# A change to a kernel

A Trainium2 kernel in raw Bass. Each change is traced through the code before it is run; then its result is given, and at the end why.

## The inputs

From the reference program:

~~~python
D_MODEL = 1024
BATCH = 1
SEQ = 256
DEPTH = 2
N_EVEN = (DEPTH + 1) // 2
N_ODD = DEPTH // 2
RMS_EPS = 1e-6
DA_HEADS = 4
DA_HEAD_DIM = 64
DA_V_DIM = 2 * DA_HEAD_DIM
DA_QK_WIDTH = 2 * DA_HEADS * DA_HEAD_DIM
DA_V_WIDTH = DA_HEADS * DA_V_DIM
Q_BLOCK = 128
ROPE_THETA = 500000.0
ROT_DIM = DA_HEAD_DIM // 4
SUBLN_EPS = 1e-5
SC_WIDTH = 512
SC_GROUPS = 8
SC_KERNEL = 3
EVEN_IN_WIDTH = 2 * DA_QK_WIDTH + DA_V_WIDTH + 3 * SC_WIDTH
EVEN_MIX_WIDTH = DA_V_WIDTH + SC_WIDTH
DN_HEADS = 8
DN_HEAD_DIM = 128
DN_WIDTH = DN_HEADS * DN_HEAD_DIM
DN_CONV = 4
DN_CHUNK = 64
ODD_IN_WIDTH = 4 * DN_WIDTH + 2 * DN_HEADS
D_FF = 3584
N_EXPERTS = 8
TOP_K = 2
EXPERT_D_FF = 3584
MOE_BLOCK = 256
PLE_DIM = 256
kernel_name = "hybrid_diffattn_shortconv_gdn_moe_trunk"
~~~

The reference program's inputs, by name, type and shape:

~~~text
x: float32 [1, 256, 1024]
p: float32 [2, 1, 256, 256]
positions: int32 [1, 256]
ln_mix: float32 [2, 1024]
ln_ffn: float32 [2, 1024]
ln_ple: float32 [2, 1024]
ln_final: float32 [1024]
w_in_even: float32 [1, 1024, 3072]
w_out_even: float32 [1, 1024, 1024]
lam_q1: float32 [1, 64]
lam_k1: float32 [1, 64]
lam_q2: float32 [1, 64]
lam_k2: float32 [1, 64]
subln_gain: float32 [1, 128]
conv_w_short: float32 [1, 3, 512]
w_in_odd: float32 [1, 1024, 4112]
conv_w_qkv: float32 [1, 4, 3072]
a_log: float32 [1, 8]
dt_bias: float32 [1, 8]
onorm_gain: float32 [1, 128]
w_out_odd: float32 [1, 1024, 1024]
w1_dense: float32 [1, 1024, 3584]
w3_dense: float32 [1, 1024, 3584]
w2_dense: float32 [1, 3584, 1024]
w_router: float32 [1, 1024, 8]
w1_moe: float32 [1, 8, 1024, 3584]
w3_moe: float32 [1, 8, 1024, 3584]
w2_moe: float32 [1, 8, 3584, 1024]
w_ple_gate: float32 [2, 1024, 1024]
w_ple_proj: float32 [2, 256, 1024]
~~~

## The kernel

This version passes the check below. Parts that the changes do not touch are left out, as marked.

~~~python
import math
from contextlib import ExitStack
import numpy as np
import concourse.bass as bass
from concourse import mybir
F32 = mybir.dt.float32
F32R = mybir.dt.float32r
I32 = mybir.dt.int32
ALU = mybir.AluOpType
ACT = mybir.ActivationFunctionType
AX = mybir.AxisListType.X
P = 128
SEQ = 256
D = 1024
NT = SEQ // P
KC = D // P
# ... lines 17 to 29 left out
FF = 3584
FJ = FF // 512
NE = 8
MAX_OVER = 3
HALF_FJ = 2 * FJ
PIECE = 2048
# ... lines 36 to 41 stand in the diff
ROWS_IN = 16 * 7
SMALL_IN = 16 * 11
LEVELS = 7
C_ID, C_UP, C_ONE, C_IOTA, C_LEV = 0, 128, 256, 384, 512
# ... lines 46 to 53 left out
P_PROJ_E = P_MLP + 3 * HALF_FJ
P_GATE_E = P_PROJ_E + 2
P_QKV_O = P_GATE_E + 4
P_Z = P_QKV_O + 12
# ... lines 58 to 64 stand in the diff
    c[:, C_ID:C_ID + P] = np.eye(P)
    c[:, C_UP:C_UP + P] = i[:, None] <= i[None, :]
    c[:, C_ONE:C_ONE + P] = 1.0
# ... lines 68 to 78 left out
def up_down_order(steps):
    order = [(0, 0), (1, 0)]
    for j in range(1, steps):
        order += [(0, j), (1, j), (2, j - 1)]
# ... lines 83 to 89 stand in the diff
    with ctx:
        def sb(name, shape, dt=F32):
            return ctx.enter_context(nc.sbuf_tensor(name, shape, dt))
        def sem(name):
            return ctx.enter_context(nc.semaphore(name))
        raw = sb("raw", [P, RAW, PIECE])
        w_hi = sb("w_hi", [P, SPLIT, PIECE], F32R)
        w_lo = sb("w_lo", [P, SPLIT, PIECE], F32R)
        with ExitStack() as place:
            x_hi, x_lo = (place.enter_context(nc.sbuf_tensor(x, [P, KC * SEQ], F32R)) for x in ("x_hi", "x_lo"))
        second_hi = sb("second_hi", [P, KC * SEQ])
        second_lo = sb("second_lo", [P, KC * SEQ])
        h = sb("h", [P, NT, D])
        hn = sb("hn", [P, NT, D])
# ... lines 104 to 140 left out
        bec = sb("bec", [P, NT, HEADS_D])
        ealog = sb("ealog", [P, HEADS_D])
        l2n = yneg[:, :, :].rearrange("p t (q n) -> p t q n", q=2).rearrange("p t q n -> p q t n")
# ... lines 144 to 153 stand in the diff
        xs_hi, xs_lo = by_chunk(x_hi), by_chunk(x_lo)
        ident = con[:, C_ID:C_ID + P]
        upper = con[:, C_UP:C_UP + P]
        ones = con[:, C_ONE:C_ONE + P]
        iota = con[:, C_IOTA:C_IOTA + P]
# ... lines 159 to 167 left out
            def take(self, *dims, dt=F32):
                self.n += 1
                size = int(np.prod(dims))
                v = self.held.enter_context(nc.sbuf_tensor(f"{self.name}{self.n}", [P, size], dt))[:, :]
                if len(dims) == 1:
                    return v
                names = "abcd"[:len(dims)]
                return v.rearrange(f"p ({' '.join(names)}) -> p {' '.join(names)}",
                                   **dict(zip(names[1:], dims[1:])))
            def close(self):
                self.held.close()
        G_MIX, G_FFN, G_PLE, G_SUB, G_ON, G_CW = 0, 16, 32, 48, 49, 50
        GAIN_AT = [G_MIX, G_FFN, G_PLE, G_MIX + KC, G_FFN + KC, G_PLE + KC]
        ar = Area("even")
# ... lines 182 to 203 left out
        ar = Area("ff")
        sil = ar.take(2, 512)
        gated = ar.take(2, 512)
        g_hi = ar.take(2, 512, dt=F32R)
        g_lo = ar.take(2, 512, dt=F32R)
        sgm = hn
        ptmp = ar.take(2, 512)
        p_tok = ar.take(NT, PLE)
        p_hi = ar.take(2, SEQ, dt=F32R)
# ... lines 213 to 226 stand in the diff
        r_eq = ar.take(NT, NE * NE)
        r_rank = ar.take(NT, NE)
# ... lines 229 to 236 left out
        r_ov = ar.take(NE)
        r_w = ar.take(NE * NE)
        r_ord = ar.take(NE)
# ... lines 240 to 245 stand in the diff
        PADW = DN_TAPS - 1 + SEQ
        upo_flat = ar.take(2 * 4 * PADW)
        upo = upo_flat.rearrange("p (a b c) -> p a b c", a=2, b=4)
        def and_in(first, x, at, names, **dims):
            return first, x[:, at:at + HEADS_D * P].rearrange(names, **dims)
        LT = and_in(ar.take(HEADS_D, P), second_hi, 0, "p (h s) -> p h s", h=HEADS_D)
        X = and_in(ar.take(HEADS_D, P), second_hi, 1024, "p (h s) -> p h s", h=HEADS_D)
# ... lines 253 to 260 left out
        ktok = upo_flat[:, 0:NT * D].rearrange("p (t h d) -> p t h d", **by_tok)
# ... lines 262 to 268 left out
        raw_in = [sem(f"raw_in{i}") for i in range(RAW)]
        hi_rdy, lo_rdy = sem("hi_rdy"), sem("lo_rdy")
        piece_used = sem("piece_used")
# ... lines 272 to 310 left out
        m_sel, m_xg_ps, m_xhi, m_xlo, m_sT_ps, m_sT = (sem(x) for x in (
            "m_sel", "m_xg_ps", "m_xhi", "m_xlo", "m_sT_ps", "m_sT"))
        m_silu, m_gated, m_gTps, m_ghi, m_glo, m_ysb, m_sc, m_add = (sem(x) for x in (
            "m_silu", "m_gated", "m_gTps", "m_ghi", "m_glo", "m_ysb", "m_sc", "m_add"))
        gffn_in, m_hn, m_hhi, m_hlo, m_y0, m_yhi = (sem(x) for x in ("gffn_in", "m_hn", "m_hhi", "m_hlo", "m_y0", "m_yhi"))
        f_out = sem("f_out")
# ... lines 317 to 322 stand in the diff
            return w.rearrange("(k p) n -> p k n", p=P)[:, :, j * SEQ:(j + 1) * SEQ]
        def part_rows(w, j):
            return w.rearrange("(k p) n -> p k n", p=P)[:, 2 * j:2 * j + 2, :]
        def split_of(n, width):
            return tuple(w[:, n % SPLIT, :].rearrange("p (k n) -> p k n", n=width) for w in (w_hi, w_lo))
# ... lines 328 to 344 left out
        def _(sp):
            def put(n, src):
                dst = raw[:, n % RAW, 0:src.shape[1] * src.shape[2]].rearrange("p (k n) -> p k n", n=src.shape[2])
                sp.dma_start(dst, src).then_inc(raw_in[n % RAW], 16)
# ... lines 349 to 369 left out
            assert 16 * len(rows) == ROWS_IN
            sp.dma_start(h[:, 0, :], x_v[:, 0, :]).then_inc(x_in[0], 16)
            sp.dma_start(h[:, 1, :], x_v[:, 1, :]).then_inc(x_in[1], 16)
            sp.dma_start(con[:, 0:P], a["con"][:, 0:P]).then_inc(id_in, 16)
            for dst, src in rows:
                sp.dma_start(dst, src).then_inc(rows_in, 16)
            for n, src in enumerate(static):
                if n == 3:
                    for dst, at in small:
                        sp.dma_start(dst, at, allow_slow_non_contiguous=True).then_inc(small_in, 16)
                if n >= RAW:
# ... lines 381 to 387 stand in the diff
                    w = w[:, :, 4 * part:4 * part + 4, j * 512:(j + 1) * 512]
# ... lines 389 to 406 stand in the diff
                sp.wait_ge(f_out, t + 1)
                sp.dma_start(out_v[:, t, :], hn[:, t, :]).then_inc(out_done, 16)
            sp.wait_ge(out_done, 16 * NT)
        @block.tensor
        def _(pe):
            def split_wait(n):
                pe.wait_ge(lo_rdy, n + 1)
# ... lines 414 to 421 left out
            def tokens_out(banks, x, n, half, tiles=NT, norm=None):
                wh, wl = split_of(n, 512)
                for t in range(tiles):
                    for k in range(4):
                        if t == 0:
                            first(norm, 4 * half + k)
                        xk = tuple(v[:, 4 * half + k, t * P:(t + 1) * P] for v in x)
                        last = product(ps[:, banks[t], :], xk, (wh[:, k, :], wl[:, k, :]),
                                       half == 0 and k == 0, half == 1 and k == 3)
                last.then_inc(piece_used, 1)
            def channels_out(bank, n, norm=None):
                wh, wl = split_of(n, SEQ)
# ... lines 434 to 440 left out
                last.then_inc(piece_used, 1)
# ... lines 442 to 445 left out
            def turn(bank, src, done):
                for c in range(4):
                    last = pe.transpose(ps[:, bank, c * P:(c + 1) * P], src[:, c * P:(c + 1) * P], ident)
                last.then_inc(done, 1)
            def norm_x(n):
                for t in range(NT):
                    pe.wait_ge(n_hn, NT * n + t + 1)
                    for k in range(KC):
                        at = (k % 2) * SEQ + t * P
# ... lines 455 to 460 left out
            pe.transpose(ps[:, 4, 128:224], rows2[0:96, :], ident[0:96, 0:96]).then_inc(st_ps, 1)
# ... lines 462 to 471 left out
            for b in range(4):
                for c in (2 * b, 2 * b + 1):
                    for t in range(NT):
                        at = (c % 2) * SEQ + t * P
# ... lines 476 to 496 left out
            for hd in range(HEADS_A):
# ... lines 498 to 500 left out
                for kt in range(NT):
                    for t in range(NT):
                        at = kt * SEQ + t * P
# ... lines 504 to 519 left out
            for b in range(2):
                for hd in (2 * b, 2 * b + 1):
                    for t in range(NT):
                        at = (hd % 2) * SEQ + t * P
# ... lines 524 to 541 left out
            for s in range(HALF_FJ):
# ... lines 543 to 550 left out
                wh, wl = split_of(n, D)
                for c in range(2):
                    for t in range(NT):
                        at = c * SEQ + t * P
                        for half in range(2):
                            cut = slice(half * 512, (half + 1) * 512)
# ... lines 557 to 561 left out
            def embed(i, wait_piece, wait_h=None):
                pe.wait_ge(pT_lo, i + 1)
                for c in range(2):
                    wait_piece(c)
                    wh, wl = (w[:, (P_PROJ_E * (1 - i) + c) % SPLIT, 0:D] for w in (w_hi, w_lo))
                    for j in range(2):
                        if c == 0 and j == 1 and wait_h is not None:
                            wait_h()
                        cut = slice(j * 512, (j + 1) * 512)
                        for t in range(NT):
                            tok = slice(t * P, (t + 1) * P)
                            last = product(ps[:, 2 * j + t, :], (p_hi[:, c, tok], p_lo[:, c, tok]),
                                           (wh[:, cut], wl[:, cut]), c == 0, c == 1)
                    last.then_inc(piece_used, 1)
                norm_x(2 + 3 * i)
                pe.wait_ge(n_lo, KC * (2 + 3 * i) + 2)
                for j in range(2):
                    for half in range(2):
                        wait_piece(2 + 2 * j + half)
                        tokens_out((4 + 2 * j, 5 + 2 * j), (xs_hi, xs_lo), P_GATE_E * (1 - i) + 2 * i + 2 * j + half,
                                   half, norm=2 + 3 * i if j == 0 else None)
# ... lines 583 to 585 left out
            def small_product(norm, bank, width, wh, wl, done):
                for t in range(NT):
                    for k in range(KC):
                        if t == 0:
                            first(norm, k)
                        tok = slice(t * P, (t + 1) * P)
# ... lines 592 to 595 left out
            def l2_sum(g):
                pe.wait_ge(l2_sq, g + 1)
                squares = bt[0][:, g % 2].rearrange("p a b -> p (a b)")
                for c in range(2):
                    for t in range(NT):
                        at = t * 8 + (2 * g + c) % 8
# ... lines 602 to 653 left out
            for t in range(NT):
                tok = slice(t * P, (t + 1) * P)
# ... lines 656 to 659 left out
                for g in range(2):
# ... lines 661 to 668 left out
                    for c in range(4):
                        last = pe.matmul(head_cols(2 + g, c), beta[:, t, 4 * g + c:4 * g + c + 1].broadcast_to([P, P]),
                                         ident, start=True, stop=True)
# ... lines 672 to 767 left out
            for t in range(NT):
                pe.wait_ge(od_nrm, t + 1)
                for hd in range(HEADS_D):
                    at = (hd % 2) * SEQ + t * P
                    last = pe.transpose(ps[:, hd // 2, at:at + P], AT[:, t, hd, :], ident)
# ... lines 773 to 781 left out
            pe.matmul(ps[:, 5, NE:2 * NE], ones, r_m[:, 0, :], start=True, stop=False)
            pe.matmul(ps[:, 5, NE:2 * NE], upper, r_m[:, 1, :], start=False, stop=True)
# ... lines 784 to 801 stand in the diff
                        pe.matmul(ps[:, 2 + 4 * t + half, :], selT[:, tok], y_hi[:, cut], start=True, stop=False)
                        pe.matmul(ps[:, 2 + 4 * t + half, :], selT[:, tok], y_lo[:, cut],
                                  start=False, stop=True).then_inc(m_sc, 1)
            pe.wait_ge(m_hlo, NT)
# ... lines 806 to 845 stand in the diff
                            for c in range(2):
# ... lines 847 to 863 stand in the diff
            def link(ins):
                count[0] += 1
                ins.then_inc(act_link, 1)
                act.wait_ge(act_link, count[0])
            def split(n, used, landed):
                act.wait_ge(raw_in[n % RAW], landed)
                if used is not None:
                    act.wait_ge(piece_used, used)
                act.activation(w_hi[:, n % SPLIT, :], raw[:, n % RAW, :], ACT.Copy).then_inc(hi_rdy, 1)
            ahead = [0]
            def splits(upto):
                while ahead[0] <= upto:
                    n = ahead[0]
                    if n in (P_PROJ_E, P_PROJ_E + 1):
                        act.wait_ge(raw_in[n % RAW], 16 * (n // RAW + 1))
                        act.wait_ge(piece_used, n - SPLIT + 1)
                        act.activation(w_hi[:, n % SPLIT, 0:D], raw[:, n % RAW, 0:D], ACT.Copy).then_inc(hi_rdy, 1)
# ... lines 881 to 885 left out
            def norm_std(n, h_wait):
                load_table(ACT.Sqrt)
                for t in range(NT):
                    h_wait(t)
                    link(act.activation(hn[:, t, :], h[:, t, :], ACT.Square, accum_out=ssq[:, n, t:t + 1]))
                    act.activation(std[:, n, t:t + 1], ssq[:, n, t:t + 1], ACT.Sqrt, scale=1.0 / D,
                                   bias=eps6[:, 0:1]).then_inc(n_std, 1)
            def h_is(n):
                return lambda t: act.wait_ge(h_ready, H_AT[n][t])
            def norm_hi(n):
                for k in range(KC):
                    act.wait_ge(n_ps, 4 * n + k // 2 + 1)
                    act.activation(xs_hi[:, k, :], ps[:, N_BANK[n] + k // 2, (k % 2) * SEQ:(k % 2 + 1) * SEQ], ACT.Copy,
                                   scale=gT[:, GAIN_AT[n] + k:GAIN_AT[n] + k + 1]).then_inc(n_hi, 1)
            act.wait_ge(eps_set, 1)
            norm_std(0, lambda t: act.wait_ge(x_in[t], 16))
# ... lines 902 to 909 left out
            for n in range(2):
                splits(P_QKV_E + 2 * n + 3)
                act.wait_ge(piece_used, P_QKV_E + 2 * n + 2)
                for t in range(NT):
                    act.activation(qk[:, t, n * 512:(n + 1) * 512], ps[:, 4 + 2 * n + t, :], ACT.Copy).then_inc(qkv_sb, 1)
            splits(P_QKV_E + 7)
            act.wait_ge(piece_used, P_QKV_E + 6)
            for t in range(NT):
                act.activation(vt[:, t, :], ps[:, t, :], ACT.Copy).then_inc(v_sb, 1)
            act.wait_ge(small_in, SMALL_IN)
            act.activation(wba_hi[:, :, :], wba[:, :, :], ACT.Copy).then_inc(small_hi, 1)
# ... lines 921 to 975 left out
            def embed(i, pieces, used):
                norm_hi(2 + 3 * i)
                for j in range(2):
                    pieces(5 + 2 * j)
                    load_table(ACT.Sigmoid)
                    used(2 * j + 4)
                    for t in range(NT):
                        act.activation(sgm[:, t, j * 512:(j + 1) * 512], ps[:, 4 + 2 * j + t, :], ACT.Sigmoid).then_inc(sgm_sb, 1)
# ... lines 984 to 1062 left out
            for t in range(NT):
                for g in range(2):
                    act.wait_ge(x1_ps, 2 * t + g + 1)
                    act.activation(X[t][:, 4 * g:4 * g + 4, :], out_of(2 * t + g), ACT.Copy).then_inc(x1_sb, 1)
            for l in range(1, LEVELS):
                for t in range(NT):
                    for g in range(2):
                        act.wait_ge(p_ps, at_level(l, t, g))
                        act.activation(pm[t][:, g], out_of(2 * t + g), ACT.Copy).then_inc(p_sb, 1)
            for g in range(2):
                act.wait_ge(u_ps, g + 1)
                act.activation(un[0][:, 4 * g:4 * g + 4, :], out_of(g), ACT.Copy).then_inc(u_sb, 1)
            for g in range(2):
                act.wait_ge(w_ps, g + 1)
                act.activation(nwT[:, 4 * g:4 * g + 4, :], out_of(6 + g), ACT.Copy, scale=-1.0).then_inc(w_sb, 1)
            for g in range(2):
                act.wait_ge(s_ps, g + 1)
                act.activation(S1[:, 4 * g:4 * g + 4, :], out_of(4 + g), ACT.Copy).then_inc(s_sb, 1)
# ... lines 1081 to 1085 left out
            for g in range(2):
                act.wait_ge(u_ps, 2 + g + 1)
                act.activation(un[1][:, 4 * g:4 * g + 4, :], out_of(6 + g), ACT.Copy).then_inc(u_sb, 1)
# ... lines 1089 to 1092 left out
            for b in range(4):
                act.wait_ge(odT_ps, b + 1)
                act.activation(xs_hi[:, 2 * b:2 * b + 2, :], ps[:, b, :].rearrange("p (c s) -> p c s", c=2), ACT.Copy,
                               scale=gT[:, G_ON:G_ON + 1]).then_inc(odT_hi, 1)
            splits(P_OUT_O + 5)
            norm_std(4, h_is(4))
            splits(P_MOE + 2)
            act.dma_start(p_tok[:, :, :], a["p"][1, 0].rearrange("(t p) d -> p t d", p=P)).then_inc(p_in, 16)
            act.dma_start(gfin[:, :], a["ln_final"].unsqueeze(0).broadcast_to([P, D])).then_inc(gfin_in, 16)
            act.dma_start(gffn[:, :], a["ln_ffn"][1:2, :].broadcast_to([P, D])).then_inc(gffn_in, 16)
            norm_hi(4)
            for t in range(NT):
                act.wait_ge(m_hn, t + 1)
                act.activation(hn_hi[:, t, :], hn[:, t, :], ACT.Copy).then_inc(m_hhi, 1)
            act.wait_ge(lg_max, 1)
            for t in range(NT):
# ... lines 1109 to 1169 stand in the diff
            for l in range(LEVELS):
                for t in range(NT):
                    for g in range(2):
# ... lines 1173 to 1183 left out
        def _(dve):
            count = [0]
            def link(ins):
                count[0] += 1
                ins.then_inc(dve_link, 1)
                dve.wait_ge(dve_link, count[0])
            def split(n, hi_count, width=PIECE):
                dve.wait_ge(hi_rdy, hi_count)
                dve.tensor_tensor(w_lo[:, n % SPLIT, 0:width], raw[:, n % RAW, 0:width],
                                  w_hi[:, n % SPLIT, 0:width].bitcast(F32), ALU.subtract).then_inc(lo_rdy, 1)
# ... lines 1194 to 1207 left out
            def norm_lo(n):
                for k in range(KC):
                    dve.wait_ge(n_hi, KC * n + 2 * (k // 2) + 2)
                    dve.scalar_tensor_tensor(xs_lo[:, k, :], ps[:, N_BANK[n] + k // 2, (k % 2) * SEQ:(k % 2 + 1) * SEQ],
                                             gT[:, GAIN_AT[n] + k:GAIN_AT[n] + k + 1], xs_hi[:, k, :].bitcast(F32),
                                             ALU.mult, ALU.subtract).then_inc(n_lo, 1)
# ... lines 1214 to 1376 left out
            def embed(i, pieces, used):
                norm_lo(2 + 3 * i)
                pieces(5)
                for j in range(2):
                    for t in range(NT):
                        dve.wait_ge(sgm_sb, 4 * i + 2 * j + t + 1)
                        link(dve.tensor_tensor(ptmp[:, t, :], sgm[:, t, j * 512:(j + 1) * 512],
                                               ps[:, 2 * j + t, :], ALU.mult))
                        add_h(t, j, ptmp[:, t, :]).then_inc(h_ready, 1)
                    if j == 0:
                        pieces(7)
# ... lines 1388 to 1477 left out
            for t in range(NT):
# ... lines 1479 to 1488 left out
                for g in range(2):
                    dve.wait_ge(bt_rdy, u + g + 1)
                    dve.tensor_tensor(XT[:, t, 4 * g:4 * g + 4, :], over(ident, 4), bt[t][:, g], ALU.subtract).then_inc(x1_rdy, 1)
            dve.wait_ge(k_sb, 4)
            for l in range(1, LEVELS):
                for t in range(NT):
                    if l == LEVELS - 1:
                        dve.wait_ge(p_ps, at_level(l, t, 1))
                        scale = dcy[:, 0, 1, :] if t == 0 else bec[:, 1, :]
                        dve.tensor_tensor(kbe[t], ktok[:, t], along(scale, P), ALU.mult).then_inc(ksc_rdy, 1)
                    for g in range(2):
# ... lines 1500 to 1508 left out
                        dve.tensor_tensor(XT[:, t, heads, :], XT[:, t, heads, :], out_of(6 + g),
                                          ALU.subtract).then_inc(x_sb, 1)
# ... lines 1511 to 1524 left out
            for b in range(4):
                dve.wait_ge(odT_hi, b + 1)
                dve.scalar_tensor_tensor(xs_lo[:, 2 * b:2 * b + 2, :], ps[:, b, :].rearrange("p (c s) -> p c s", c=2),
                                         gT[:, G_ON:G_ON + 1], xs_hi[:, 2 * b:2 * b + 2, :].bitcast(F32),
                                         ALU.mult, ALU.subtract).then_inc(odT_lo, 1)
            link(dve.memset(zero, 0.0))
            dve.tensor_copy(y_hi, zero.broadcast_to([P, D]))
            dve.tensor_copy(selT, zero.broadcast_to([P, SEQ]))
            dve.tensor_copy(y_lo, zero.broadcast_to([P, D])).then_inc(m_ysb, 2)
            for j in range(2):
                splits(P_OUT_O + 2 * j + 3)
                dve.wait_ge(piece_used, P_OUT_O + 2 * j + 2)
# ... lines 1537 to 1551 stand in the diff
            norm_lo(4)
            dve.wait_ge(gffn_in, 16)
            for t in range(NT):
                dve.tensor_tensor(hn[:, t, :], hn[:, t, :], gffn, ALU.mult).then_inc(m_hn, 1)
            for t in range(NT):
                dve.wait_ge(m_hhi, t + 1)
                dve.tensor_tensor(hn_lo[:, t, :], hn[:, t, :], hn_hi[:, t, :].bitcast(F32), ALU.subtract).then_inc(m_hlo, 1)
            dve.wait_ge(lg_ps, 1)
            link(dve.tensor_copy(r_l, ps[:, 4, 0:NT * NE].rearrange("p (t e) -> p t e", t=NT)))
            link(dve.tensor_reduce(r_mx, r_l, AX, ALU.max))
            dve.tensor_scalar(r_nmx, r_mx, -1.0, None, ALU.mult).then_inc(lg_max, 1)
            for t in range(NT):
                other, own = over(r_l[:, t, :], NE), along(r_l[:, t, :], NE)
                dve.tensor_tensor(r_gt[:, t, :].rearrange("p (e f) -> p e f", e=NE), other, own, ALU.is_gt)
                last = dve.tensor_tensor(r_eq[:, t, :].rearrange("p (e f) -> p e f", e=NE), other, own, ALU.is_equal)
# ... lines 1567 to 1586 left out
            link(dve.tensor_tensor(w3, con[:, C_LOW:C_LOW + NE * NE].rearrange("p (e f) -> p e f", e=NE),
                                   over(r_ov, NE), ALU.mult))
            link(dve.tensor_reduce(r_ord, w3, AX, ALU.add))
            for i in range(MAX_OVER):
                last = dve.tensor_scalar(r_sl[:, i, :], r_ord, float(i), None, ALU.is_equal)
            link(last)
            link(dve.tensor_tensor(r_sl, r_sl, over(r_ov, MAX_OVER), ALU.mult))
            for t in range(NT):
                last = dve.tensor_tensor(r_t[:, t], r_sl, over(r_im[:, t, :], MAX_OVER), ALU.mult)
            link(last)
            link(dve.tensor_reduce(posb[:, :, NE:NE + MAX_OVER], r_t, AX, ALU.add))
            link(dve.tensor_scalar(posb[:, :, NE:NE + MAX_OVER], posb[:, :, NE:NE + MAX_OVER], -1.0 - P, None, ALU.add))
            for t in range(NT):
                last = dve.tensor_tensor(r_t[:, t], r_sl, over(gateb[:, t, 0:NE], MAX_OVER), ALU.mult)
            link(last)
            link(dve.tensor_reduce(gateb[:, :, NE:NE + MAX_OVER], r_t, AX, ALU.add))
            tokens_lo(0)
# ... lines 1604 to 1662 stand in the diff
                link(dve.reciprocal(rstd[:, 6, t:t + 1], std[:, 6, t:t + 1]))
                dve.scalar_tensor_tensor(hn[:, t, :], h[:, t, :], rstd[:, 6, t:t + 1], gfin, ALU.mult, ALU.mult).then_inc(f_out, 1)
# ... lines 1665 to 1681 left out
~~~

## The check

Each version is built for the chip and then run in the instruction-level simulator with its race detector on. The run must end, and the outputs must be finite and agree with the reference within bounds. A version can fail by a data race, a semaphore race, a deadlock, NaN or inf, wrong values, a read of memory that it has not written, or a refusal by the build. The simulator fills memory that was never written with NaN and refuses most reads of bytes that still belong to an earlier tile. The race detector takes semaphore waits and drains, with what follows from them, as order. Queue order serves between TensorE's matmuls and transposes, except in the row-tile case below; on another engine it does not order a compute instruction's write after an earlier compute instruction's read, whatever the distance. It also counts as data races, when nothing orders them, two engines on one PSUM bank and 32-partition quadrant, reads included; two matmuls from different row tiles of one tiling mode into one bank and quadrant; and two Pool instructions in which different Q7 cores both read or both write the same 16 partitions, the cores being counted from each operand's start partition. A wait on an engine's compute instruction covers its earlier compute instructions. Most reads of SBUF or PSUM bytes last written under another tensor's name are refused, padding included.

## Change 1, to the kernel above

~~~diff
--- before.py
+++ after.py
@@ -36,6 +36,8 @@
 RAW = 6
 SPLIT = 3
 PER_BLOCK = 6 * FJ
+STEPS = 2 * FJ
+PER_PAIR = 2 * PER_BLOCK
 PLE = 256
 NEG = -1.0e30
 TWO_PI = (6.28125, 0.0019350051879882812, 2 * math.pi - 6.28125 - 0.0019350051879882812)
@@ -58,7 +60,7 @@
 P_OUT_O = P_Z + 4
 P_MOE = P_OUT_O + 4
 for ring in (RAW, SPLIT):
-    assert P_MOE % ring == 0 and PER_BLOCK % ring == 0
+    assert P_MOE % ring == 0 and PER_PAIR % ring == 0
 def shape_constants():
     c = np.zeros((P, C_W), np.float32)
     i = np.arange(P)
@@ -83,7 +85,7 @@
     return order + [(2, steps - 1)]
 MLP_ORDER = up_down_order(HALF_FJ)
 MLP_AT = {key: P_MLP + i for i, key in enumerate(MLP_ORDER)}
-MOE_ORDER = [(m, j, part) for m, j in up_down_order(FJ) for part in range(2)]
+MOE_ORDER = [(m, s, part) for m, s in up_down_order(STEPS) for part in range(2)]
 MOE_AT = {key: i for i, key in enumerate(MOE_ORDER)}
 def trunk(nc, a, out):
     ctx = ExitStack()
@@ -144,10 +146,7 @@
         l2f = ba[:, :, :].rearrange("p t (q n) -> p t q n", q=2).rearrange("p t q n -> p q t n")
         zero = eps5[:, 2:3]
         table = eps5[:, 1:2]
-        NBC = NE + MAX_OVER + 1
-        posb = sb("posb", [P, NT, NBC])
-        gateb = sb("gateb", [P, NT, NBC])
-        blk_i = sb("blk_i", [P, 16], I32)
+        NBC = NE + MAX_OVER + 3
         ps = ctx.enter_context(nc.psum_tensor("ps", [P, 8, 512], F32))
         def by_chunk(x, n=SEQ):
             return x[:, 0:KC * n].rearrange("p (k s) -> p k s", k=KC)
@@ -213,14 +212,14 @@
         p_lo = ar.take(2, SEQ, dt=F32R)
         gfin = ar.take(D)
         gffn = ar.take(D)
-        xg_hi, xg_lo = by_chunk(x_hi, P), by_chunk(x_lo, P)
+        xg_hi, xg_lo = xs_hi, xs_lo
         hn_hi = ar.take(NT, D, dt=F32R)
         hn_lo = ar.take(NT, D, dt=F32R)
         y_hi = ar.take(D, dt=F32R)
         y_lo = ar.take(D, dt=F32R)
-        sel = ar.take(NT, P, dt=F32R)
+        sel = ar.take(NT, 2 * P, dt=F32R)
         selT = ar.take(SEQ, dt=F32R)
-        gsel = ar.take(NT)
+        gsel = ar.take(2, NT)
         gslot = ar.take(1)
         r_l = ar.take(NT, NE)
         r_gt = ar.take(NT, NE * NE)
@@ -240,6 +239,9 @@
         r_sl = ar.take(MAX_OVER, NE)
         r_t = ar.take(NT, MAX_OVER, NE)
         blk_f = ar.take(16)
+        posb = ar.take(NT, NBC)
+        gateb = ar.take(NT, NBC)
+        blk_i = ar.take(16, dt=I32)
         ar.close()
         ar = Area("odd")
         qkvT = ar.take(QKV_CHUNKS, SEQ)
@@ -317,6 +319,7 @@
         H_AT = {1: (3, 4), 2: (6, 8), 3: (11, 12), 4: (15, 16), 6: (19, 20)}
         H_MOE = (3, 4)
         N_BANK = (0, 4, 4, 4, 0, 4)
+        G_BANK = (6, 7, 2, 3)
         def part_k(w, j, half):
             return w.rearrange("(k p) n -> p k n", p=P)[:, 4 * half:4 * half + 4, j * 512:(j + 1) * 512]
         def part_n(w, j):
@@ -381,7 +384,8 @@
                     sp.wait_ge(lo_rdy, n - RAW + 1)
                 put(n, src)
             def expert_piece(e, i):
-                m, j, part = MOE_ORDER[i]
+                m, s, part = MOE_ORDER[i]
+                j = s % FJ
                 w = a[("w1_moe", "w3_moe", "w2_moe")[m]].rearrange("o e (k p) n -> p (o e) k n", p=P)
                 w = w[:, bass.ds(e, 1)]
                 if m < 2:
@@ -389,18 +393,18 @@
                 else:
                     w = w[:, :, 4 * j + 2 * part:4 * j + 2 * part + 2, :]
                 return w.rearrange("p o k n -> p (o k) n")
-            for i in range(PER_BLOCK):
+            for i in range(PER_PAIR):
                 sp.wait_ge(lo_rdy, P_MOE + i - RAW + 1)
-                put(i, expert_piece(0, i))
+                put(i, expert_piece(MOE_ORDER[i][1] // FJ, i))
             sp.wait_ge(tab_rdy, 1)
-            nblk = sp.value_load(blk_i[0:1, 15:16], min_val=NE, max_val=NE + MAX_OVER)
-            with sp.Fori(1, nblk) as b:
-                e = sp.value_load(blk_i[0:1, bass.ds(b, 1)], min_val=0, max_val=NE - 1)
-                for i in range(PER_BLOCK):
-                    sp.wait_ge(lo_rdy, b * PER_BLOCK + (P_MOE + i - RAW + 1))
-                    put(i, expert_piece(e, i))
+            npair = sp.value_load(blk_i[0:1, 15:16], min_val=NE // 2, max_val=(NE + MAX_OVER + 1) // 2)
+            with sp.Fori(1, npair) as b:
+                e = [sp.value_load(blk_i[0:1, bass.ds(2 * b + u, 1)], min_val=0, max_val=NE - 1) for u in range(2)]
+                for i in range(PER_PAIR):
+                    sp.wait_ge(lo_rdy, b * PER_PAIR + (P_MOE + i - RAW + 1))
+                    put(i, expert_piece(e[MOE_ORDER[i][1] // FJ], i))
             for i, src in enumerate(proj_w[1] + gate_w[1]):
-                sp.wait_ge(lo_rdy, nblk * PER_BLOCK + (P_MOE + i - RAW + 1))
+                sp.wait_ge(lo_rdy, npair * PER_PAIR + (P_MOE + i - RAW + 1))
                 put(i, src)
             out_v = out.rearrange("o (t p) d -> p (o t) d", p=P)
             for t in range(NT):
@@ -784,18 +788,18 @@
             pe.matmul(ps[:, 5, 2 * NE:3 * NE], ones, r_m[:, 0, :], start=True, stop=False)
             pe.matmul(ps[:, 5, 2 * NE:3 * NE], ones, r_m[:, 1, :], start=False, stop=True).then_inc(rk_ps, 1)
             def gather():
-                for q in range(2):
-                    for c in range(4):
+                for q, bank in enumerate(G_BANK):
+                    for c in range(2):
                         for t in range(NT):
-                            tok = slice((4 * q + c) * P, (4 * q + c + 1) * P)
-                            pe.matmul(ps[:, 6 + q, c * P:(c + 1) * P], hn_hi[:, t, tok], sel[:, t, :],
+                            chunk = slice((2 * q + c) * P, (2 * q + c + 1) * P)
+                            pe.matmul(ps[:, bank, c * SEQ:(c + 1) * SEQ], hn_hi[:, t, chunk], sel[:, t, :],
                                       start=(t == 0), stop=False)
-                            last = pe.matmul(ps[:, 6 + q, c * P:(c + 1) * P], hn_lo[:, t, tok], sel[:, t, :],
+                            last = pe.matmul(ps[:, bank, c * SEQ:(c + 1) * SEQ], hn_lo[:, t, chunk], sel[:, t, :],
                                              start=False, stop=(t == NT - 1))
                     last.then_inc(m_xg_ps, 1)
-            def scatter(b):
+            def scatter(done):
                 for half in range(2):
-                    pe.wait_ge(m_ysb, b * 2 + (half + 1))
+                    pe.wait_ge(m_ysb, done + (half + 1))
                     cut = slice(half * 512, (half + 1) * 512)
                     for t in range(NT):
                         tok = slice(t * P, (t + 1) * P)
@@ -806,40 +810,27 @@
             pe.wait_ge(m_sel, 1)
             gather()
             pe.wait_ge(tab_rdy, 1)
-            nblk = pe.value_load(blk_i[0:1, 15:16], min_val=NE, max_val=NE + MAX_OVER)
-            with pe.Fori(0, nblk) as b:
+            npair = pe.value_load(blk_i[0:1, 15:16], min_val=NE // 2, max_val=(NE + MAX_OVER + 1) // 2)
+            with pe.Fori(0, npair) as b:
                 def ready(i):
-                    pe.wait_ge(lo_rdy, b * PER_BLOCK + (P_MOE + i + 1))
-                def up(m, j):
+                    pe.wait_ge(lo_rdy, b * PER_PAIR + (P_MOE + i + 1))
+                def up(m, s):
+                    u = s // FJ
+                    x = tuple(v[:, :, u * P:(u + 1) * P] for v in (xg_hi, xg_lo))
                     for half in range(2):
-                        i = MOE_AT[m, j, half]
+                        i = MOE_AT[m, s, half]
                         ready(i)
-                        tokens_out((2 * (j % 2) + m,), (xg_hi, xg_lo), i, half, 1)
-                pe.wait_ge(m_xlo, b * 2 + 2)
-                up(0, 0)
-                scatter(b)
-                up(1, 0)
-                pe.wait_ge(m_add, b * 4 + 4)
-                for t in range(NT):
-                    pe.transpose(ps[:, 6, t * P:(t + 1) * P], sel[:, t, :].bitcast(F32), ident)
-                for t in range(NT):
-                    last = pe.matmul(ps[:, 6, SEQ:SEQ + 1], sel[:, t, :].bitcast(F32), gsel[:, t:t + 1],
-                                     start=(t == 0), stop=(t == NT - 1))
-                last.then_inc(m_sT_ps, 1)
-                for j in range(FJ):
-                    if j + 1 < FJ:
-                        up(0, j + 1)
-                    pe.wait_ge(m_gated, b * FJ + (j + 1))
-                    turn(2 * (j % 2), gated[:, j % 2, :], m_gTps)
-                    if j + 1 < FJ:
-                        up(1, j + 1)
-                    else:
-                        pe.wait_ge(m_sel, b + 2)
-                        pe.wait_ge(m_sT, b + 1)
-                        gather()
-                    pe.wait_ge(m_glo, b * FJ + (j + 1))
+                        tokens_out((2 * (s % 2) + m,), x, i, half, 1)
+                def slots_out(u):
+                    for t in range(NT):
+                        pe.transpose(ps[:, 6, t * P:(t + 1) * P], sel[:, t, u * P:(u + 1) * P].bitcast(F32), ident)
+                    for t in range(NT):
+                        last = pe.matmul(ps[:, 6, SEQ:SEQ + 1], sel[:, t, u * P:(u + 1) * P].bitcast(F32),
+                                         gsel[:, u, t:t + 1], start=(t == 0), stop=(t == NT - 1))
+                    last.then_inc(m_sT_ps, 1)
+                def down(s):
                     for part in range(2):
-                        i = MOE_AT[2, j, part]
+                        i = MOE_AT[2, s, part]
                         ready(i)
                         wh, wl = split_of(i, D)
                         for half in range(2):
@@ -847,17 +838,41 @@
                                 at = (2 * part + c) * P
                                 cut = slice(half * 512, (half + 1) * 512)
                                 last = product(ps[:, 4 + half, :],
-                                               (g_hi[:, j % 2, at:at + P], g_lo[:, j % 2, at:at + P]),
-                                               (wh[:, c, cut], wl[:, c, cut]),
-                                               j == 0 and part == 0 and c == 0, j == FJ - 1 and part == 1 and c == 1)
-                            if j == FJ - 1 and part == 1 and half == 0:
+                                               (g_hi[:, s % 2, at:at + P], g_lo[:, s % 2, at:at + P]),
+                                               (wh[:, c, cut], wl[:, c, cut]), s % FJ == 0 and part == 0 and c == 0,
+                                               s % FJ == FJ - 1 and part == 1 and c == 1)
+                            if s % FJ == FJ - 1 and part == 1 and half == 0:
                                 last.then_inc(m_y0, 1)
                         last.then_inc(piece_used, 1)
-            pe.wait_ge(m_xlo, nblk * 2 + 2)
+                pe.wait_ge(m_xlo, b * 4 + 4)
+                up(0, 0)
+                scatter(b * 4)
+                up(1, 0)
+                pe.wait_ge(m_add, b * 8 + 4)
+                slots_out(0)
+                for s in range(STEPS):
+                    if s + 1 < STEPS:
+                        up(0, s + 1)
+                    pe.wait_ge(m_gated, b * STEPS + (s + 1))
+                    turn(2 * (s % 2), gated[:, s % 2, :], m_gTps)
+                    if s + 1 < STEPS:
+                        up(1, s + 1)
+                    else:
+                        pe.wait_ge(m_sel, b + 2)
+                        pe.wait_ge(m_sT, b * 2 + 2)
+                        gather()
+                    pe.wait_ge(m_glo, b * STEPS + (s + 1))
+                    if s == FJ:
+                        scatter(b * 4 + 2)
+                    down(s)
+                    if s == FJ:
+                        pe.wait_ge(m_add, b * 8 + 8)
+                        slots_out(1)
+            pe.wait_ge(m_xlo, npair * 4 + 4)
             turn_p(1)
-            scatter(nblk)
-            embed(1, lambda i: pe.wait_ge(lo_rdy, nblk * PER_BLOCK + (P_MOE + i + 1)),
-                  lambda: pe.wait_ge(m_add, nblk * 4 + H_MOE[1]))
+            scatter(npair * 4)
+            embed(1, lambda i: pe.wait_ge(lo_rdy, npair * PER_PAIR + (P_MOE + i + 1)),
+                  lambda: pe.wait_ge(m_add, npair * 8 + H_MOE[1]))
         @block.scalar
         def _(act):
             count = [0]
@@ -1109,61 +1124,72 @@
                 last = act.activation(r_e[:, t, :], r_l[:, t, :], ACT.Exp, bias=r_nmx[:, t:t + 1])
             last.then_inc(lg_exp, 1)
             def tokens_hi(done):
-                for q in range(2):
+                for q, bank in enumerate(G_BANK):
                     act.wait_ge(m_xg_ps, done + (q + 1))
-                    act.activation(xg_hi[:, 4 * q:4 * q + 4, :], ps[:, 6 + q, :].rearrange("p (c s) -> p c s", c=4),
+                    act.activation(xg_hi[:, 2 * q:2 * q + 2, :], ps[:, bank, :].rearrange("p (c s) -> p c s", c=2),
                                    ACT.Copy).then_inc(m_xhi, 1)
             tokens_hi(0)
             act.wait_ge(tab_rdy, 1)
-            nblk = act.value_load(blk_i[0:1, 15:16], min_val=NE, max_val=NE + MAX_OVER)
-            with act.Fori(0, nblk) as b:
+            npair = act.value_load(blk_i[0:1, 15:16], min_val=NE // 2, max_val=(NE + MAX_OVER + 1) // 2)
+            with act.Fori(0, npair) as b:
                 at = [SPLIT]
                 def pieces(upto):
                     while at[0] <= upto:
                         i = at[0]
-                        split(i, b * PER_BLOCK + (P_MOE + i - SPLIT + 1),
-                              b * (16 * PER_BLOCK // RAW) + 16 * ((P_MOE + i) // RAW + 1))
+                        split(i, b * PER_PAIR + (P_MOE + i - SPLIT + 1),
+                              b * (16 * PER_PAIR // RAW) + 16 * ((P_MOE + i) // RAW + 1))
                         at[0] += 1
-                def silu_of(j):
-                    i = MOE_AT[0, j, 1]
+                def silu_of(s):
+                    i = MOE_AT[0, s, 1]
                     pieces(i + 2)
-                    act.wait_ge(piece_used, b * PER_BLOCK + (P_MOE + i + 1))
-                    act.activation(sil[:, j % 2, :], ps[:, 2 * (j % 2), :], ACT.Silu).then_inc(m_silu, 1)
+                    act.wait_ge(piece_used, b * PER_PAIR + (P_MOE + i + 1))
+                    act.activation(sil[:, s % 2, :], ps[:, 2 * (s % 2), :], ACT.Silu).then_inc(m_silu, 1)
+                def slots_in(u):
+                    act.wait_ge(m_sT_ps, b * 2 + (u + 1))
+                    act.activation(gslot, ps[:, 6, SEQ:SEQ + 1], ACT.Copy)
+                    act.activation(selT, ps[:, 6, 0:SEQ], ACT.Copy).then_inc(m_sT, 1)
+                def y_first(u):
+                    i = MOE_AT[2, u * FJ + FJ - 1, 1]
+                    act.wait_ge(m_sT, b * 2 + (u + 1))
+                    for half in range(2):
+                        if half == 0:
+                            act.wait_ge(m_y0, b * 2 + (u + 1))
+                        else:
+                            act.wait_ge(piece_used, b * PER_PAIR + (P_MOE + i + 1))
+                        act.activation(y_hi[:, half * 512:(half + 1) * 512], ps[:, 4 + half, :], ACT.Copy,
+                                       scale=gslot[:, 0:1]).then_inc(m_yhi, 1)
                 silu_of(0)
                 pieces(MOE_AT[1, 0, 1] + 2)
-                act.wait_ge(m_sT_ps, b + 1)
-                act.activation(gslot, ps[:, 6, SEQ:SEQ + 1], ACT.Copy)
-                act.activation(selT, ps[:, 6, 0:SEQ], ACT.Copy).then_inc(m_sT, 1)
-                for j in range(FJ):
-                    if j + 1 < FJ:
-                        silu_of(j + 1)
+                slots_in(0)
+                for s in range(STEPS):
+                    if s == FJ:
+                        pieces(MOE_AT[2, s - 1, 1] + 2)
+                        y_first(0)
+                    if s == FJ + 1:
+                        pieces(MOE_AT[2, s - 1, 1] + 2)
+                        slots_in(1)
+                    if s + 1 < STEPS:
+                        silu_of(s + 1)
                     else:
-                        pieces(MOE_AT[2, j - 1, 1] + 2)
-                    act.wait_ge(m_gTps, b * FJ + (j + 1))
-                    act.activation(g_hi[:, j % 2, :], ps[:, 2 * (j % 2), :], ACT.Copy).then_inc(m_ghi, 1)
-                tokens_hi(b * 2 + 2)
-                pieces(PER_BLOCK + 1)
-                act.wait_ge(m_sT, b + 1)
-                for half in range(2):
-                    if half == 0:
-                        act.wait_ge(m_y0, b + 1)
-                    else:
-                        act.wait_ge(piece_used, b * PER_BLOCK + (P_MOE + PER_BLOCK))
-                    act.activation(y_hi[:, half * 512:(half + 1) * 512], ps[:, 4 + half, :], ACT.Copy,
-                                   scale=gslot[:, 0:1]).then_inc(m_yhi, 1)
-                pieces(PER_BLOCK + 2)
+                        pieces(MOE_AT[2, s - 1, 1] + 2)
+                    act.wait_ge(m_gTps, b * STEPS + (s + 1))
+                    act.activation(g_hi[:, s % 2, :], ps[:, 2 * (s % 2), :], ACT.Copy).then_inc(m_ghi, 1)
+                tokens_hi(b * 4 + 4)
+                pieces(PER_PAIR + 1)
+                y_first(1)
+                pieces(PER_PAIR + 2)
             p_first(1)
-            norm_std(5, lambda t: act.wait_ge(m_add, nblk * 4 + H_MOE[t]))
+            norm_std(5, lambda t: act.wait_ge(m_add, npair * 8 + H_MOE[t]))
             tail = [SPLIT]
             def tail_pieces(upto):
                 while tail[0] <= min(upto, 5):
                     i = tail[0]
                     width = D if i < 2 else PIECE
-                    act.wait_ge(raw_in[i % RAW], nblk * (16 * PER_BLOCK // RAW) + 16 * ((P_MOE + i) // RAW + 1))
-                    act.wait_ge(piece_used, nblk * PER_BLOCK + (P_MOE + i - SPLIT + 1))
+                    act.wait_ge(raw_in[i % RAW], npair * (16 * PER_PAIR // RAW) + 16 * ((P_MOE + i) // RAW + 1))
+                    act.wait_ge(piece_used, npair * PER_PAIR + (P_MOE + i - SPLIT + 1))
                     act.activation(w_hi[:, i % SPLIT, 0:width], raw[:, i % RAW, 0:width], ACT.Copy).then_inc(hi_rdy, 1)
                     tail[0] += 1
-            embed(1, tail_pieces, lambda i: act.wait_ge(piece_used, nblk * PER_BLOCK + (P_MOE + i)))
+            embed(1, tail_pieces, lambda i: act.wait_ge(piece_used, npair * PER_PAIR + (P_MOE + i)))
             norm_std(6, h_is(6))
         @block.gpsimd
         def _(pool):
@@ -1537,15 +1563,17 @@
                 for t in range(NT):
                     add_h(t, j, ps[:, 4 + 2 * j + t, :]).then_inc(h_ready, 1)
             def select(b):
-                for t in range(NT):
-                    dve.tensor_scalar(sel[:, t, :], iota, posb[:, t, bass.ds(b, 1)], None, ALU.is_equal)
-                    last = dve.tensor_copy(gsel[:, t:t + 1], gateb[:, t, bass.ds(b, 1)])
+                for u in range(2):
+                    for t in range(NT):
+                        dve.tensor_scalar(sel[:, t, u * P:(u + 1) * P], iota, posb[:, t, bass.ds(2 * b + u, 1)], None,
+                                          ALU.is_equal)
+                        last = dve.tensor_copy(gsel[:, u, t:t + 1], gateb[:, t, bass.ds(2 * b + u, 1)])
                 last.then_inc(m_sel, 1)
             def tokens_lo(done):
-                for q in range(2):
+                for q, bank in enumerate(G_BANK):
                     dve.wait_ge(m_xhi, done + (q + 1))
-                    dve.tensor_tensor(xg_lo[:, 4 * q:4 * q + 4, :], ps[:, 6 + q, :].rearrange("p (c s) -> p c s", c=4),
-                                      xg_hi[:, 4 * q:4 * q + 4, :].bitcast(F32), ALU.subtract).then_inc(m_xlo, 1)
+                    dve.tensor_tensor(xg_lo[:, 2 * q:2 * q + 2, :], ps[:, bank, :].rearrange("p (c s) -> p c s", c=2),
+                                      xg_hi[:, 2 * q:2 * q + 2, :].bitcast(F32), ALU.subtract).then_inc(m_xlo, 1)
             dve.wait_ge(h_ready, H_AT[4][1])
             norm_hn(4)
             splits(P_MOE + 2)
@@ -1604,59 +1632,69 @@
             link(dve.tensor_tensor(r_sl, r_sl, over(con[:, C_EID:C_EID + NE], MAX_OVER), ALU.mult))
             dve.tensor_reduce(blk_f[:, NE:NE + MAX_OVER], r_sl, AX, ALU.add)
             dve.tensor_copy(blk_f[:, 0:NE], con[:, C_EID:C_EID + NE])
-            link(dve.tensor_reduce(blk_f[:, 15:16], r_ov, AX, ALU.add))
-            link(dve.tensor_scalar(blk_f[:, 15:16], blk_f[:, 15:16], float(NE), None, ALU.add))
+            link(dve.tensor_reduce(blk_f[:, 14:15], r_ov, AX, ALU.add))
+            link(dve.tensor_scalar(blk_f[:, 15:16], blk_f[:, 14:15], 0.5, float(NE // 2), ALU.is_gt, ALU.add))
+            link(dve.tensor_scalar(blk_f[:, 14:15], blk_f[:, 14:15], 2.5, None, ALU.is_gt))
+            link(dve.tensor_tensor(blk_f[:, 15:16], blk_f[:, 15:16], blk_f[:, 14:15], ALU.add))
             dve.tensor_copy(blk_i[:, :], blk_f).then_inc(tab_rdy, 1)
             dve.wait_ge(tab_rdy, 1)
-            nblk = dve.value_load(blk_i[0:1, 15:16], min_val=NE, max_val=NE + MAX_OVER)
-            def adds(b):
+            npair = dve.value_load(blk_i[0:1, 15:16], min_val=NE // 2, max_val=(NE + MAX_OVER + 1) // 2)
+            def adds(done):
                 for half in range(2):
                     for t in range(NT):
-                        dve.wait_ge(m_sc, b * 4 + (2 * half + t + 1))
+                        dve.wait_ge(m_sc, done + (2 * half + t + 1))
                         add_h(t, half, ps[:, 2 + 4 * t + half, :]).then_inc(m_add, 1)
-            with dve.Fori(0, nblk) as b:
+            with dve.Fori(0, npair) as b:
                 at = [SPLIT]
                 def pieces(upto):
                     while at[0] <= upto:
-                        split(at[0], b * PER_BLOCK + (P_MOE + at[0] + 1))
+                        split(at[0], b * PER_PAIR + (P_MOE + at[0] + 1))
                         at[0] += 1
+                def y_second(u):
+                    for half in range(2):
+                        cut = slice(half * 512, (half + 1) * 512)
+                        dve.wait_ge(m_yhi, b * 4 + (2 * u + half + 1))
+                        dve.scalar_tensor_tensor(y_lo[:, cut], ps[:, 4 + half, :], gslot[:, 0:1],
+                                                 y_hi[:, cut].bitcast(F32), ALU.mult, ALU.subtract).then_inc(m_ysb, 1)
                 pieces(3)
-                adds(b)
-                for j in range(FJ):
-                    i = MOE_AT[1, j, 1]
+                adds(b * 8)
+                for s in range(STEPS):
+                    i = MOE_AT[1, s, 1]
                     pieces(i + 2)
-                    dve.wait_ge(piece_used, b * PER_BLOCK + (P_MOE + i + 1))
-                    dve.wait_ge(m_silu, b * FJ + (j + 1))
-                    dve.tensor_tensor(gated[:, j % 2, :], sil[:, j % 2, :], ps[:, 2 * (j % 2) + 1, :],
+                    dve.wait_ge(piece_used, b * PER_PAIR + (P_MOE + i + 1))
+                    dve.wait_ge(m_silu, b * STEPS + (s + 1))
+                    dve.tensor_tensor(gated[:, s % 2, :], sil[:, s % 2, :], ps[:, 2 * (s % 2) + 1, :],
                                       ALU.mult).then_inc(m_gated, 1)
-                    if j == 0:
-                        dve.wait_ge(m_sT_ps, b + 1)
+                    if s == FJ:
+                        pieces(MOE_AT[2, s - 1, 1] + 2)
+                        y_second(0)
+                    if s == FJ + 2:
+                        dve.wait_ge(m_sT_ps, b * 2 + 2)
                         select(b + 1)
-                    if j + 1 < FJ:
-                        pieces(MOE_AT[0, j + 1, 1] + 2)
+                    if s + 1 < STEPS:
+                        pieces(MOE_AT[0, s + 1, 1] + 2)
                     else:
-                        pieces(MOE_AT[2, j - 1, 1] + 2)
-                    dve.wait_ge(m_ghi, b * FJ + (j + 1))
-                    dve.tensor_tensor(g_lo[:, j % 2, :], ps[:, 2 * (j % 2), :], g_hi[:, j % 2, :].bitcast(F32),
+                        pieces(MOE_AT[2, s - 1, 1] + 2)
+                    dve.wait_ge(m_ghi, b * STEPS + (s + 1))
+                    dve.tensor_tensor(g_lo[:, s % 2, :], ps[:, 2 * (s % 2), :], g_hi[:, s % 2, :].bitcast(F32),
                                       ALU.subtract).then_inc(m_glo, 1)
-                tokens_lo(b * 2 + 2)
-                pieces(PER_BLOCK + 1)
-                for half in range(2):
-                    cut = slice(half * 512, (half + 1) * 512)
-                    dve.wait_ge(m_yhi, b * 2 + (half + 1))
-                    dve.scalar_tensor_tensor(y_lo[:, cut], ps[:, 4 + half, :], gslot[:, 0:1], y_hi[:, cut].bitcast(F32),
-                                             ALU.mult, ALU.subtract).then_inc(m_ysb, 1)
-                pieces(PER_BLOCK + 2)
+                    if s == FJ:
+                        pieces(MOE_AT[2, s, 1])
+                        adds(b * 8 + 4)
+                tokens_lo(b * 4 + 4)
+                pieces(PER_PAIR + 1)
+                y_second(1)
+                pieces(PER_PAIR + 2)
             p_second(1)
-            adds(nblk)
-            dve.wait_ge(m_add, nblk * 4 + H_MOE[1])
+            adds(npair * 8)
+            dve.wait_ge(m_add, npair * 8 + H_MOE[1])
             norm_hn(5)
             tail = [SPLIT]
             def tail_pieces(upto):
                 while tail[0] <= min(upto, 5):
-                    split(tail[0], nblk * PER_BLOCK + (P_MOE + tail[0] + 1), D if tail[0] < 2 else PIECE)
+                    split(tail[0], npair * PER_PAIR + (P_MOE + tail[0] + 1), D if tail[0] < 2 else PIECE)
                     tail[0] += 1
-            embed(1, tail_pieces, lambda i: dve.wait_ge(piece_used, nblk * PER_BLOCK + (P_MOE + i)))
+            embed(1, tail_pieces, lambda i: dve.wait_ge(piece_used, npair * PER_PAIR + (P_MOE + i)))
             dve.wait_ge(gfin_in, 16)
             for t in range(NT):
                 dve.wait_ge(n_std, 6 * NT + t + 1)
~~~

### Trace

1. The diff in order.
- Constants: `STEPS = 2 * FJ` = 14, `PER_PAIR = 2 * PER_BLOCK` = 84; the ring assertion now covers 84.
- `MOE_ORDER` runs over 14 steps; `s % FJ` is the weight chunk, `s // FJ` the block of the pair.
- `NBC` goes from 12 to 14. `posb`, `gateb`, `blk_i` move into the area "ff".
- `xg_hi/xg_lo` become `xs_hi/xs_lo`; `sel` is 256 wide per t; `gsel` is [2, NT]. New `G_BANK = (6, 7, 2, 3)`.
- SP: first pair static, later pairs read `blk_i[2b]` and `blk_i[2b+1]`; the number of pairs is `npair`.
- PE: gather over four banks, `scatter(done)`, `slots_out(u)`, `down(s)`, a mid-trip scatter at s == 7.
- ACT: four-bank `tokens_hi`, `slots_in`, `y_first`. DVE: `select`, `tokens_lo`, `y_second`, `adds(done)`, the table of `npair`.

2. Rings and raw semaphores. 84 % 6 = 0 and 84 % 3 = 0, so slots repeat each trip. A trip adds 16 * 84 / 6 = 224 to each `raw_in`, matching `b * (16 * PER_PAIR // RAW)`. Closed.

3. Trip count. For v overflow blocks, `is_gt 0.5, add 4` gives 4 + (v > 0.5), then (v > 2.5) is added: v = 0, 1, 2, 3 gives 4, 5, 5, 6, which is ceil((8+v)/2). `max_val` = 12 // 2 = 6. With v = 1 the pad block is column 9: `r_sl` is zero there, so posb is 0 - 1 - 128 = -129, no iota value equals it, and the gate is 0. It adds nothing.

4. Highest column. The last `select(b + 1)` has b = 5 and reads columns 12 and 13, inside 14. Who writes columns 11 to 13? The fill is in the left-out lines. `blk_f` column 11 likewise; `dve.tensor_copy(blk_i[:, :], blk_f)` reads all 16 columns in both versions, so its fill too lies in left-out lines. These stay open without a finding.

5. First gather, banks 2 and 3. `N_BANK[4]` = 0, so norm 4 occupied banks 0 to 3. Does the gather overwrite them too early? PE waits `m_hlo` NT; DVE posts it after `norm_lo(4)` and after `m_hhi`, which ACT posts after `norm_hi(4)`. Both readers are covered. The writes of `xg_hi` wait `m_xg_ps`, after PE's logit products on the same bytes. Closed. Within a bank the group c = 0 ends before c = 1 starts, so clearing the bits of the whole bank costs no partial sum; 256 columns per group fit.

6. Counts. Per gather `m_xg_ps`, `m_xhi`, `m_xlo` each gain 4, and trip b waits `b * 4 + 4`. `m_ysb` starts at 2 and gains 4 per trip: `scatter(0)` waits 1, 2, `scatter(2)` waits 3, 4, and `scatter(4)` in the next trip 5, 6. `m_sc` and `m_add` gain 8 per trip. All agree.

7. Trip start. PE waits `m_xlo` 4, so all four gather banks are read. `up(0, 0)` writes bank 0, `scatter(0)` banks 2, 6, 3, 7, `up(1, 0)` bank 1. Before bank 6 is reused by `slots_out(0)`, and bank 2 by `up(0, 1)`, PE waits `m_add` 4. Closed.

8. Middle, s = 7. Piece indices: (0,7) = 40, 41; (1,7) = 42, 43; (2,6) = 44, 45; (0,8) = 46, 47; (1,8) = 48, 49; (2,7) = 50, 51. ACT `pieces(47)` needs 45 pieces used, which `down(6)` part 0 gives. `y_first(0)` waits `m_y0` 1 and piece 45. DVE has split 44 and 45 through `pieces(45)` before the gated product, so `down(6)` can run. DVE `pieces(47)` then lets PE run `up(0, 8)`, and `pieces(49)`, after `y_second(0)`, feeds `up(1, 8)`. PE turns s = 7 into bank 2, waits `m_glo` 8, then runs `scatter(2)`: the transpose in bank 2 has been read by ACT and DVE. `down(7)` starts bank 4 after `m_ysb` 4, so the old y is read. DVE `pieces(51)` precedes `adds(4)`, so `down(7)` gets pieces 50 and 51. No cycle.

9. s = 8 and 9. ACT `pieces(53)` needs 51 pieces used, met by `down(7)` part 0. `slots_out(1)` waits `m_add` 8. `slots_in(1)` overwrites `gslot` and `selT` after `m_sT_ps` 2, which follows their readers. `select(b + 1)` at s = 9 waits `m_sT_ps` 2, after the last PE reads of the old `sel` and `gsel`. Closed.

10. Last step, s = 13. 13 % 2 = 1, so `turn(2 * (s % 2), gated[:, s % 2, :], m_gTps)` writes bank 2. In the old loop the last j was 6, whose bank was 0, and the gather used 6 and 7. Now `s + 1 < STEPS` is false and PE runs:
`pe.wait_ge(m_sel, b + 2)`
`pe.wait_ge(m_sT, b * 2 + 2)`
`gather()`
Only afterwards comes `pe.wait_ge(m_glo, b * STEPS + (s + 1))`. The third pass of `gather()` has bank = `G_BANK[2]` = 2, the bank just turned.

11. Do the two waits before the gather cover bank 2's readers? The readers are ACT `act.activation(g_hi[:, s % 2, :], ps[:, 2 * (s % 2), :], ...)` after `m_gTps` 14, and DVE `g_lo` after `m_ghi` 14. In trip 0, `m_sel` 2 was posted at DVE's s = 9, and `m_sT` 2 at ACT's s = 8. Both precede the two reads in their own queues, so neither covers them. The `ready` waits concern weight pieces; the last lo pieces 80 and 81 were split at DVE's s = 13 before `g_lo`, and PE does not wait on them before the gather anyway. Of the waits on DVE before it, `m_gated` 14 reaches furthest, and it too is before `g_lo`. Nothing orders the gather's writes after either read.

12. Is the conflict real in memory? ACT reads all 512 columns of bank 2 on 128 partitions; the gather writes columns 0 to 255 and then 256 to 511 of the same bank. Same bytes, same quadrants, two engines. The Trainium skill's PSUM page says such an overlap raises a collision and must be guarded by semaphore per bank and quadrant. The sixteen matmuls into banks 6 and 7 give ACT some time, but time is no order. If the write came first, `g_hi` would hold gathered tokens, so wrong values are possible as well.

13. Bank 3 at s = 13: its reader, the gated product, is covered by `m_gated` 14. Banks 6 and 7: the adds are covered by `m_add` 8, the transposes by `m_sT` 2. Only bank 2 is exposed, in each trip.

14. After the loop, `scatter(npair * 4)` waits the proper `m_ysb`, and `m_add` `npair * 8 + 4` agrees with `H_MOE[1]`. SP waits `lo_rdy` at `npair * 84`, consistent.

15. Weighing. The missing order in bank 2 between the gather and the reads of `g_hi` and `g_lo` is present on every schedule, already in trip 0. Possible unwritten columns in `posb` or `gateb` rest on unseen lines and matter only at high trip counts. No deadlock appeared. The forecast is a data race on PSUM bank 2.

Verdict before the run: it fails with a data race (chance of passing: 4 in 100).

### Result

The version failed with a data race.

~~~text
PsumBankConflict: PSUM bank conflict (core 0): Activation READ(ps) and the earlier PE WRITE(ps) both use PSUM bank 2, partitions 0-31, and nothing orders them: the earlier instruction is PE instruction #5010 and engine Activation is only synchronized with PE instructions through #4991.
Prior Instruction I-6740 :  PE Matmult out=[dt.float32@ps_set+1024:[[4096, 128], [1, 256]]] in=[dt.float32r@ff15_set+256:[[512, 128], [1, 256]], dt.float32r@ff11_set+1536:[[2048, 128], [1, 128]]] start_tensor_calc=False stop_tensor_calc=False tile_size=(128, 128) tile_position=(0, 0) 
Current Instruction I-8266 : ACT Activation wait:S[m_gTps]>=R[Activation_tmp_8263] out=[dt.float32r@ff3_set+512:[[1024, 128], [1, 512]]] in=[dt.float32@ps_set+1024:[[4096, 128], [1, 512]], 0, 1, 0] func=ActivationFunctionType.Copy  update:S[m_ghi]++1
~~~

## Trying a fix

Steps 10 to 12 found this fault: PE #5010 is the matmul into `ps_set+1024`, bank 2 columns 0 to 255, from the end-of-trip `gather()`, and I-8266 is the Activation writing `g_hi` slot 1. PE must wait `m_glo` before the gather; that covers DVE's read and, through `m_ghi`, Activation's, without altering banks or counts.

~~~diff
--- before.py
+++ after.py
@@ -861,4 +861,5 @@
                         pe.wait_ge(m_sel, b + 2)
                         pe.wait_ge(m_sT, b * 2 + 2)
+                        pe.wait_ge(m_glo, b * STEPS + (s + 1))
                         gather()
                     pe.wait_ge(m_glo, b * STEPS + (s + 1))
~~~

The wait puts both readers of bank 2 before the gather. It cannot form a cycle: `g_lo` at s = 13 needs pieces 82 and 83 split, hence piece 80 used, and `down(12)` came before the turn. No count changes. What remains is what the race may have hidden in later trips, chiefly the fill of columns 11 to 13 of `posb` and `gateb`, which rests on left-out lines. That is a moderate risk; a pass is expected. Chance of passing: 84 in 100.

The patched version passed the check.

The run confirms that `m_glo` before the end-of-trip gather closes the fault without deadlock; nothing was run on a chip. "PE must wait `m_glo` before the gather" is too strong: by the printed lines, bank 0 in place of 2 in `G_BANK`, its readers already covered, would also do; that was not run. The patch cures the fault but adds order: the passes into banks 6 and 7, which come first, need no such wait, so it could stand between them and the pass into bank 2. Bank 3 needs none either, but its pass follows bank 2's in the queue. The forecast's remark on fills rests on left-out lines.

## Why change 1 failed

An engine may write a bank and 32-partition quadrant that other engines have read only when waits or drains, with what follows from them, put the write after every such read. Before the change `gather()` could precede the `m_glo` wait because its banks and the last turned bank were disjoint. An odd last step together with a wider `G_BANK` ended that, and no wait took its place.

The missing order is real on a chip too: the Trainium skill's PSUM page gives a collision error and wrong data for overlapping accesses.

The trace in hindsight. The verdict before the run was right. Steps 10 to 12 decided it.

Step 11 errs in a side remark: "the last lo pieces 80 and 81 were split at DVE's s = 13 before `g_lo`". DVE goes on with `pieces(MOE_AT[2, s - 1, 1] + 2)`, that is 83, so 82 and 83 are the last. "PE does not wait on them before the gather anyway" is false for 80 and 81: `down(12)` waits for both before the gather. In that trip only 82 and 83 are waited for afterwards. The finding stands, since all four are split before `g_lo`.

Step 4 left the fills of `posb`, `gateb` and `blk_f` open on left-out lines. The copy into `blk_i` reads all 16 columns of `blk_f` whatever the trip count, so the run of the patched version shows that they were written. For `posb` and `gateb` it shows this only for the columns that its trip count reached, and the value in column 11 of `blk_f` matters only at six trips. Step 5 placed the logit products from left-out lines.

To carry over. When a gather or prefetch is widened to more PSUM banks, or the number of loop steps before it changes, take the last loop step, work out which bank its parity selects, and check that a wait before the new write covers every reader of that bank.
